# A change to a kernel

A Trainium2 kernel in raw Bass. Each change is traced through the code before it is run; then its result is given, and at the end why.

## The inputs

From the reference program:

~~~python
D_MODEL = 1024
BATCH = 1
SEQ = 1024
DEPTH = 2
DEC_BATCH = 8
DEC_SEQ = 1
PAST_LEN = 256
PAGE_SIZE = 128
MLSTM_HEADS = 4
MLSTM_DV = D_MODEL // 2 // MLSTM_HEADS
MLSTM_DK = MLSTM_DV // 2
MLSTM_CHUNK = 128
FOX_HEADS = 8
FOX_DH = D_MODEL // 2 // FOX_HEADS
Q_BLOCK = 128
RWKV_DH = 64
RWKV_HEADS = D_MODEL // RWKV_DH
RWKV_DECAY_RANK = 64
RWKV_A_RANK = 64
RWKV_G_RANK = 128
FFN_HIDDEN = -(-8 * D_MODEL // (3 * 256)) * 256
EPS = 1e-6
GN_EPS = 64e-5
IN_SIZES = (MLSTM_HEADS * MLSTM_DK, MLSTM_HEADS * MLSTM_DK, MLSTM_HEADS * MLSTM_DV, MLSTM_HEADS * MLSTM_DV,
            MLSTM_HEADS, MLSTM_HEADS, FOX_HEADS * FOX_DH, FOX_HEADS * FOX_DH, FOX_HEADS * FOX_DH, FOX_HEADS)
IN_COLS = sum(IN_SIZES)
MIX_WIDTH = MLSTM_HEADS * MLSTM_DV + FOX_HEADS * FOX_DH
kernel_name = 'mlstm_fox_rwkv7_hybrid_step'
~~~

The reference program's inputs, by name, type and shape:

~~~text
x_prompt: float32 [1, 1024, 1024]
x_sample: float32 [8, 1, 1024]
cache_fox_k: float32 [1, 20, 128, 8, 64]
cache_fox_v: float32 [1, 20, 128, 8, 64]
cache_fox_lf: float32 [1, 20, 128, 8]
state_mlstm_c: float32 [1, 8, 4, 64, 128]
state_mlstm_n: float32 [1, 8, 4, 64]
state_mlstm_m: float32 [1, 8, 4]
state_rwkv_s: float32 [1, 8, 16, 64, 64]
state_rwkv_shift: float32 [1, 8, 1024]
page_table: int32 [8, 2]
norm_g: float32 [2, 4, 1024]
hyb_w_in: float32 [1, 1024, 3088]
mlstm_i_bias: float32 [1, 4]
mlstm_f_bias: float32 [1, 4]
mlstm_out_g: float32 [1, 512]
fox_f_bias: float32 [1, 8]
hyb_w_out: float32 [1, 1024, 1024]
rwkv_mix: float32 [1, 6, 1024]
rwkv_w_r: float32 [1, 1024, 1024]
rwkv_w_k: float32 [1, 1024, 1024]
rwkv_w_v: float32 [1, 1024, 1024]
rwkv_w_o: float32 [1, 1024, 1024]
rwkv_w0: float32 [1, 1024]
rwkv_w1: float32 [1, 1024, 64]
rwkv_w2: float32 [1, 64, 1024]
rwkv_a0: float32 [1, 1024]
rwkv_a1: float32 [1, 1024, 64]
rwkv_a2: float32 [1, 64, 1024]
rwkv_g1: float32 [1, 1024, 128]
rwkv_g2: float32 [1, 128, 1024]
rwkv_k_k: float32 [1, 1024]
rwkv_k_a: float32 [1, 1024]
rwkv_r_k: float32 [1, 16, 64]
rwkv_ln_w: float32 [1, 1024]
rwkv_ln_b: float32 [1, 1024]
ffn_w_gate: float32 [2, 1024, 2816]
ffn_w_up: float32 [2, 1024, 2816]
ffn_w_down: float32 [2, 2816, 1024]
~~~

## The kernel

This version passes the check below. Parts that the changes do not touch are left out, as marked.

~~~python
import math
from contextlib import ExitStack
import numpy as np
import concourse.bass as bass
from concourse import mybir
F32 = mybir.dt.float32
F32R = mybir.dt.float32r
I32 = mybir.dt.int32
ALU = mybir.AluOpType
ACT = mybir.ActivationFunctionType
AX = mybir.AxisListType
P = 128
D = 1024
TP = 1024
NS = 8
T = TP + NS
KT = D // P
NCH = 3
CH = T // NCH
NT = TP // P
EPS = 1e-6
GN_EPS = 64e-5
HID = 2816
HT = HID // P
HG = 4
HGROUPS = HT // HG
HREST = HT - HG * HGROUPS
MH, DK, DV = 4, 64, 128
FH, DH = 8, 64
# ... lines 30 to 32 left out
START = 1
LN2 = math.log(2.0)
class Steps:
    def __init__(self, sem, names):
        self.sem, self.names = sem, list(names)
# ... lines 38 to 41 left out
    def chain(self, eng, ins, name, n=None):
        ins.then_inc(self.sem, 1)
        eng.wait_ge(self.sem, (self[name] if n is None else self.of(name, n)) + START)
class Order:
    def __init__(self, sem, names, ahead, first, end, items):
        self.sem, self.value, self.done = sem, {}, 0
# ... lines 48 to 57 left out
def decoder_step(nc, io):
    with ExitStack() as ctx:
# ... lines 60 to 68 left out
        def sem(name):
            sems.append(ctx.enter_context(nc.semaphore(name)))
            return sems[-1]
        def start(eng, part):
            for s in sems[part::5]:
                eng.sem_inc(s, START)
        def dram(name, shape):
            return nc.dram_tensor(name, shape, F32, kind="Internal").ap()
        ident = sb("ident", [P, P])
        ones = sb("ones", [P, P])
        base_xT = take(KT * T * 4)
        xT = nc.alloc_sbuf_tensor_at("xT", [P, KT, T], F32, offset=base_xT)
# ... lines 81 to 84 left out
        w_hi, w_lo = (nc.alloc_sbuf_tensor_at(n, [P, 2, KT, P], F32R, offset=slots[n]) for n in ("w_hi", "w_lo"))
# ... lines 86 to 106 left out
        gains = vecs[:, 0:64].rearrange("p (n k) -> p n k", k=KT)
        def vec(name, k):
            return vecs[:, VEC[name] + k:VEC[name] + k + 1]
        ROW = T * 4
        act_hi = at("hl", "act_hi", [P, KT, T], 0, F32R)
        act_lo = at("hl", "act_lo", [P, KT, T], KT * ROW, F32R)
        oT = at("o", "oT", [P, KT, T], 0)
        hid_hi = at("h", "hid_hi", [P, HG, T], 0, F32R)
        hid_lo = at("h", "hid_lo", [P, HG, T], HG * ROW, F32R)
        sq = at("s", "sq", [P, 2, T], 0)
        hf = at("s", "hf", [P, 2, T], 0)
        acc = at("s", "acc", [P, T], 2 * ROW)
        sg = at("s", "sg", [P, T], 2 * ROW)
        rstd = at("s", "rstd", [P, T], 3 * ROW)
        lnv = at("s", "lnv", [P, T], 4 * ROW)
        stage = at("s", "stage", [P, 2, T], 3 * ROW)
        PS = ctx.enter_context(nc.psum_tensor("PS", [P, 8, 512], F32))
# ... lines 124 to 131 left out
        w_split = [sem("w_split0"), sem("w_split1")]
        psum_full = [sem("psum_full0"), sem("psum_full1")]
        psum_free = [sem("psum_free0"), sem("psum_free1")]
        act_ready = sem("act_ready")
        hf_ready, hi_ready = sem("hf_ready"), sem("hi_ready")
        sq_ready, sq_used, ss_ready, ln_ready, rstd_ready = (
            sem(s) for s in ("sq_ready", "sq_used", "ss_ready", "ln_ready", "rstd_ready"))
        x_ready = sem("x_ready")
# ... lines 140 to 142 left out
        hid_hi_ready, hid_ready = sem("hid_hi_ready"), sem("hid_ready")
# ... lines 144 to 147 left out
        plan = {}
# ... lines 149 to 166 left out
        def setup_gpsimd(pool):
            pool.memset(w_raw[:, :, :, :], 0.0).then_inc(setup_done, 1)
            pool.memset(ident[:, :], 0.0).then_inc(setup_done, 1)
            pool.memset(ones[:, :], 1.0).then_inc(setup_done, 1)
# ... lines 171 to 198 left out
        def load_x_tensor(pe):
            pe.wait_ge(setup_done, 8 + START)
            for t in range(NT):
                pe.wait_ge(x_loaded[t * XP // NT], 16 + START)
                for half in range(2):
                    if t >= 2:
                        pe.wait_ge(xt_free[half], t - 1 + START)
# ... lines 206 to 208 left out
                    mm.then_inc(xt_full[half], 1)
# ... lines 210 to 219 left out
            nc.tensor.transpose(PS[:, 5, P:172], vec_in[0:44, 1, :], ident[0:44, 0:44]).then_inc(vec_full, 1)
        def spread_tensor(pe, b):
            n = NT // 2
            pe.wait_ge(x_squared, (n if b == 0 else NT + 1) + START)
            for t in range(n):
                mm = nc.tensor.matmul(PS[:, 6 + b, P * t:P * t + P], ss_col[:, n * b + t:n * b + t + 1].broadcast_to([P, P]), ident[:, :],
                                      start=True, stop=True)
            if b:
                mm = nc.tensor.matmul(PS[:, 4, 0:NS], ss_col[0:NS, NT:NT + 1].broadcast_to([NS, P]), ident[0:NS, 0:NS],
                                      start=True, stop=True)
            mm.then_inc(ss_spread[b], 1)
        def x_copy(eng_copy, half, t):
            src = PS[:, 2 * (t % 2) + half, :].rearrange("p (k n) -> p k n", k=4)
            return eng_copy(xT[:, 4 * half:4 * half + 4, P * t:P * t + P], src)
        def load_x_scalar(act):
# ... lines 235 to 241 left out
            for t in range(NT):
# ... lines 243 to 249 left out
                x_copy(nc.scalar.copy, 0, t).then_inc(xt_free[0], 1)
# ... lines 251 to 253 left out
            half_rstd(0, slice(0, TP // 2), PS[:, 6, :])
            act.wait_ge(xt_full[0], NT + 1 + START)
            nc.scalar.copy(xT[:, :, TP:T], PS[:, 0, 0:KT * NS].rearrange("p (k n) -> p k n", k=KT)).then_inc(xt_free[0], 1)
            half_rstd(1, slice(TP // 2, TP), PS[:, 7, :])
            half_rstd(1, slice(TP, T), PS[:, 4, 0:NS])
            act.wait_ge(x_ln, 3 + START)
            nc.scalar.activation(rstd[:, :], lnv[:, :], ACT.Exp, scale=-0.5).then_inc(rstd_ready, 1)
# ... lines 261 to 263 left out
                x_copy(nc.vector.tensor_copy, 1, t).then_inc(xt_free[1], 1)
            dve.wait_ge(vec_full, 1 + START)
            nc.vector.tensor_copy(vecs[:, :], PS[:, 5, 0:172]).then_inc(gain_in, 1)
            dve.wait_ge(xt_free[0], NT + 1 + START)
            dve.wait_ge(xt_free[1], NT + START)
        SUMMED_ON_TENSOR = (2, 4, 6)
# ... lines 270 to 279 stand in the diff
            g = KT * (n - 1) + k
            if g >= 2:
                act.wait_ge(sq_used, g - 1 + START)
            return nc.scalar.activation(squares(n, k) if len(src.shape) == 2 else chunks(squares(n, k)), src, ACT.Square).then_inc(sq_ready, 1)
        def rstd_scalar(act, n):
            nc.scalar.preload_act_table_set("natural_log_exp_and_others")
            sum_ready(act, n)
            nc.scalar.activation(chunks(lnv[:, :]), PS[:, 5:8, 0:CH] if n in DEFERRED else banks(0), ACT.Ln, bias=EPS_C, scale=1.0 / D).then_inc(ln_ready, 1)
            act.wait_ge(ln_ready, n + START)
            nc.scalar.activation(rstd[:, :], lnv[:, :], ACT.Exp, scale=-0.5).then_inc(rstd_ready, 1)
# ... lines 290 to 294 left out
        def sum_vector(dve, n, k):
            g = KT * (n - 1) + k
            dve.wait_ge(sq_ready, g + 1 + START)
            if k == 0:
                nc.vector.tensor_copy(acc[:, :], sq[:, k % 2, :]).then_inc(sq_used, 1)
            else:
# ... lines 301 to 307 stand in the diff
                pe.wait_ge(ln_ready, n - 1 + START)
                for k in range(KT):
                    pe.wait_ge(sq_ready, KT * (n - 1) + k + 1 + START)
                    for c in range(NCH):
# ... lines 312 to 321 stand in the diff
            for k in range(KT + 1):
                if k < KT:
                    if k >= 2:
                        dve.wait_ge(act_ready, KT * r + k - 1 + START)
                    make(k).then_inc(hf_ready, 1)
                if k >= 1:
                    dve.wait_ge(hf_ready, KT * made(r) + k + START)
                    dve.wait_ge(hi_ready, KT * r + k + START)
                    nc.vector.tensor_tensor(act_lo[:, k - 1, :], hf[:, (k - 1) % 2, :],
                                            act_hi[:, k - 1, :].bitcast(F32), ALU.subtract).then_inc(act_ready, 1)
        def split_scalar(act, r):
            for k in range(KT):
                act.wait_ge(hf_ready, KT * made(r) + k + 1 + START)
                nc.scalar.copy(act_hi[:, k, :], hf[:, k % 2, :]).then_inc(hi_ready, 1)
        def normed(dve, n):
            dve.wait_ge(rstd_ready, n + 1 + START)
            dve.wait_ge(gain_in, 1 + START)
            return lambda k: nc.vector.scalar_tensor_tensor(hf[:, k % 2, :], xT[:, k, :], gains[:, n, k:k + 1],
                                                            rstd[:, :], ALU.mult, ALU.mult)
        add_t = sem("add_t")
        def add_normed_vector(dve, n, m):
            dve.wait_ge(rstd_ready, n + 1 + START)
            if n == 5:
                dve.wait_ge(x_back, 16 + START)
            for k in range(KT + 1):
                if k < KT:
                    if k >= 2:
                        dve.wait_ge(x_ready, KT * m + k - 1 + START)
                    nc.vector.scalar_tensor_tensor(hf[:, k % 2, :], oT[:, k, :], gains[:, n, k:k + 1], rstd[:, :],
                                                   ALU.mult, ALU.mult).then_inc(add_t, 1)
                if k >= 1:
                    dve.wait_ge(add_t, KT * m + k + START)
                    nc.vector.tensor_tensor(xT[:, k - 1, :], xT[:, k - 1, :], hf[:, (k - 1) % 2, :],
                                            ALU.add).then_inc(x_ready, 1)
        def add_split_vector(dve, n, m, r):
            dve.wait_ge(rstd_ready, n + 1 + START)
            if n == 5:
                dve.wait_ge(x_back, 16 + START)
            for k in range(KT + 2):
                if k < KT:
                    if k >= 2:
                        dve.wait_ge(x_ready, KT * m + k - 1 + START)
                    nc.vector.scalar_tensor_tensor(hf[:, k % 2, :], oT[:, k, :], gains[:, n, k:k + 1], rstd[:, :],
                                                   ALU.mult, ALU.mult).then_inc(add_t, 1)
                if 1 <= k <= KT:
                    dve.wait_ge(add_t, KT * m + k + START)
                    nc.vector.tensor_tensor(xT[:, k - 1, :], xT[:, k - 1, :], hf[:, (k - 1) % 2, :],
                                            ALU.add).then_inc(x_ready, 1)
# ... lines 370 to 373 left out
        def gain_split_scalar(act, n, m):
            for k in range(KT):
                act.wait_ge(x_ready, KT * m + k + 1 + START)
                nc.scalar.activation(act_hi[:, k, :], xT[:, k, :], ACT.Identity, scale=gains[:, n, k:k + 1]).then_inc(hi_ready, 1)
                square_scalar(act, n, k, xT[:, k, :])
            rstd_scalar(act, n)
        def load_w(sp, u, k, src, dst=None):
            sp.wait_ge(w_split[u], k + START)
            sp.dma_start(w_raw[:, u, 0:src.shape[1], :] if dst is None else dst, src).then_inc(w_loaded[u], 16)
        def split_w(pool, u, k, kts, hi_count):
            pool.wait_ge(w_loaded[u], 16 * (k + 1) + START)
            pool.wait_ge(psum_full[u], k + START)
            pool.sem_inc(w_turn, 1)
            nc.gpsimd.tensor_copy(w_hi[:, u, 0:kts, :], w_raw[:, u, 0:kts, :]).then_inc(w_hi_done, 1)
            pool.wait_ge(w_hi_done, hi_count + START)
            nc.gpsimd.tensor_tensor(w_lo[:, u, 0:kts, :], w_raw[:, u, 0:kts, :],
                                    w_hi[:, u, 0:kts, :].bitcast(F32), ALU.subtract).then_inc(w_split[u], 1)
# ... lines 391 to 395 left out
        def tile_products(pe, u, k, hi, lo, kts, ready, ready_base):
            pe.wait_ge(w_split[u], k + 1 + START)
            pe.wait_ge(psum_free[u], k + START)
            for kt in range(kts):
                pe.wait_ge(ready, ready_base + kt + 1 + START)
# ... lines 401 to 404 left out
            mm.then_inc(psum_full[u], 1)
# ... lines 406 to 410 left out
        def load_pairs(sp, name, pairs, w, c0=0, k_off=0):
# ... lines 412 to 415 left out
        def store_scalar(act, name, pairs, dst, row0, s0, func=ACT.Copy, k_off=0):
            k0, k1 = plan[name][0] + k_off, plan[name][1] + k_off
            with act.Fori(0, pairs) as i:
                for u, k in ((0, k0), (1, k1)):
                    act.wait_ge(psum_full[u], k + i + 1 + START)
                    act.wait_ge(stored[u], (i + s0) * 16 + START)
                    nc.scalar.activation(chunks(stage[:, u, :]), banks(u), func).then_inc(psum_free[u], 1)
                    act.wait_ge(psum_free[u], k + i + 1 + START)
                    act.dma_start(dst[bass.ds(i * (2 * P) + (row0 + P * u), P), :], stage[:, u, :]).then_inc(stored[u], 16)
        def keep_scalar(act, name, n, r):
            act.wait_ge(act_ready, KT * (r + 1) + START)
            for j in range(KT):
                u = j % 2
                k = plan[name][u] + j // 2
                act.wait_ge(psum_full[u], k + 1 + START)
                square_scalar(act, n, j, banks(u))
                nc.scalar.copy(chunks(oT[:, j, :]), banks(u)).then_inc(psum_free[u], 1)
# ... lines 433 to 436 left out
        def ffn_groups(eng, body):
            with eng.Fori(0, HGROUPS) as g:
                body(g, HG)
            body(HGROUPS, HREST)
        def ffn_sync(sp, l):
            name = f"ffn{l}"
            k0, k1 = plan[name]
            wg, wu, wd = ffn_weights(l)
            def body(g, n):
                with sp.Fori(0, n) as i:
                    load_w(sp, 0, g * 8 + (i + k0), wg[:, :, bass.ds(g * (HG * P) + i * P, P)])
                    load_w(sp, 1, g * 8 + (i + k1), wu[:, :, bass.ds(g * (HG * P) + i * P, P)])
                with sp.Fori(0, KT // 2) as i:
                    for u, k in ((0, k0), (1, k1)):
                        load_w(sp, u, g * 8 + (i + (k + n)), wd[:, bass.ds(g * HG, n), bass.ds(i * (2 * P) + P * u, P)])
            ffn_groups(sp, body)
        def ffn_gpsimd(pool, l):
            k0, k1 = plan[f"ffn{l}"]
            def body(g, n):
                for count, kts, off in ((n, KT, 0), (KT // 2, n, n)):
                    with pool.Fori(0, count) as i:
# ... lines 458 to 460 left out
        def ffn_tensor(pe, l, r, norm):
            k0, k1 = plan[f"ffn{l}"]
            def first_gate():
                pe.wait_ge(ln_ready, norm - 1 + START)
                pe.wait_ge(w_split[0], k0 + 1 + START)
                pe.wait_ge(psum_free[0], k0 + START)
                pe.wait_ge(psum_free[1], k1 + START)
                for kt in range(KT):
                    pe.wait_ge(sq_ready, KT * (norm - 1) + kt + 1 + START)
                    for c in range(NCH):
                        mm = nc.tensor.matmul(PS[:, 5 + c, 0:CH], ones[:, :], squares(norm, kt)[:, CH * c:CH * c + CH], start=(kt == 0), stop=(kt == KT - 1))
                    mm.then_inc(sq_used, 1)
                    pe.wait_ge(act_ready, KT * r + kt + 1 + START)
                    for c in range(NCH):
                        for part, (w, x) in enumerate(((w_hi, act_hi), (w_hi, act_lo), (w_lo, act_hi))):
                            mm = nc.tensor.matmul(PS[:, c, 0:CH], w[:, 0, kt, :], x[:, kt, CH * c:CH * c + CH],
                                                  start=(kt == 0 and part == 0), stop=(kt == KT - 1 and part == 2))
                mm.then_inc(psum_full[0], 1)
                pe.wait_ge(ln_ready, norm + START)
                tile_products(pe, 1, k1, act_hi, act_lo, KT, act_ready, KT * r)
            def body(g, n, done=0):
# ... lines 482 to 490 stand in the diff
                body(g, HG)
            body(HGROUPS, HREST)
        def ffn_scalar(act, l, n):
            k0, k1 = plan[f"ffn{l}"]
            h0 = l * HT
            def body(g, count):
                with act.Fori(0, count) as i:
                    act.wait_ge(psum_free[0], g * 8 + (i + (k0 + 1)) + START)
                    act.wait_ge(hid_ready, g * HG + (i + h0) + START)
                    nc.scalar.activation(sg[:, :], hf[:, 1, :], ACT.Silu).then_inc(sg_ready, 1)
                    act.wait_ge(psum_free[1], g * 8 + (i + (k1 + 1)) + START)
                    nc.scalar.copy(hid_hi[:, bass.ds(i, 1), :], hf[:, 0:1, :]).then_inc(hid_hi_ready, 1)
            ffn_groups(act, body)
            act.wait_ge(hid_ready, (l + 1) * HT + START)
            for j in range(KT):
                act.wait_ge(psum_free[j % 2], HGROUPS * 8 + (k0, k1)[j % 2] + HREST + j // 2 + 1 + START)
                square_scalar(act, n, j, oT[:, j, :])
            rstd_scalar(act, n)
        def ffn_vector(dve, l, m, norm):
            k0, k1 = plan[f"ffn{l}"]
            h0 = l * HT
            dve.wait_ge(act_ready, KT * (m + 1) + START)
            nc.vector.memset(oT[:, :, :], 0.0).then_inc(o_zero, 1)
            dve.wait_ge(o_zero, l + 1 + START)
            dve.wait_ge(rstd_ready, norm + START)
            def body(g, n):
                with dve.Fori(0, n) as i:
                    dve.wait_ge(psum_full[0], g * 8 + (i + (k0 + 1)) + START)
                    dve.wait_ge(sg_ready, g * HG + (i + h0) + START)
                    nc.vector.tensor_tensor(chunks(hf[:, 1, :]), banks(0), chunks(rstd[:, :]), ALU.mult).then_inc(psum_free[0], 1)
                    dve.wait_ge(sg_ready, g * HG + (i + (h0 + 1)) + START)
                    nc.vector.tensor_tensor(sg[:, :], sg[:, :], rstd[:, :], ALU.mult).then_inc(sg_scaled, 1)
                    dve.wait_ge(sg_scaled, g * HG + (i + (h0 + 1)) + START)
                    dve.wait_ge(psum_full[1], g * 8 + (i + (k1 + 1)) + START)
                    nc.vector.tensor_tensor(chunks(hf[:, 0, :]), banks(1), chunks(sg[:, :]), ALU.mult).then_inc(psum_free[1], 1)
                    dve.wait_ge(hid_hi_ready, g * HG + (i + (h0 + 1)) + START)
                    nc.vector.tensor_tensor(hid_lo[:, bass.ds(i, 1), :], hf[:, 0:1, :],
                                            hid_hi[:, bass.ds(i, 1), :].bitcast(F32), ALU.subtract).then_inc(hid_ready, 1)
                if n == HREST:
                    return
                with dve.Fori(0, KT // 2) as i:
                    for u, k in ((0, k0), (1, k1)):
                        dve.wait_ge(psum_full[u], g * 8 + (i + (k + n + 1)) + START)
                        tile = oT[:, bass.ds(2 * i + u, 1), :].rearrange("p o (c n) -> p (o c) n", c=NCH)
                        nc.vector.tensor_tensor(tile, banks(u), tile, ALU.add).then_inc(psum_free[u], 1)
            ffn_groups(dve, body)
            for j in range(KT):
                dve.wait_ge(psum_full[j % 2], HGROUPS * 8 + (k0, k1)[j % 2] + HREST + j // 2 + 1 + START)
# ... lines 539 to 545 stand in the diff
        lfs = dram("lfs", [2, MH, NS])
        g_ig, g_lf, g_ff, g_t0, g_t1, g_b, g_M, g_wi = (
            at("h", n, [FH, T], i * ROW) for i, n in enumerate(("g_ig", "g_lf", "g_ff", "g_t0", "g_t1", "g_b", "g_M", "g_wi")))
        pack = at("o", "pack", [96, TP], 0)
        cols = at("o", "cols", [P, NT, 96], 4096)
        fresh = at("o", "fresh", [FH, TP], 7168)
# ... lines 552 to 598 left out
        def gates_cols_tensor(pe):
# ... lines 600 to 605 left out
            nc.tensor.transpose(PS[0:NS, 7, 384:384 + FH], g_ff[:, TP:T], ident[0:FH, 0:FH]).then_inc(cols_full, 1)
        def gates_scalar(act):
            row = lambda ap: ap.rearrange("p (c n) -> p c n", c=NCH)
            act.wait_ge(bias_in, 48 + START)
            act.wait_ge(psum_full[0], 1 + START)
            GA.chain(act, nc.scalar.activation(row(g_ig[0:MH, :]), PS[0:MH, 0:3, 0:CH], ACT.Identity, bias=bias_i[:, :]), "ig")
            GA.chain(act, nc.scalar.copy(row(g_t0[0:MH, :]), PS[32:32 + MH, 0:3, 0:CH]), "mf")
            nc.scalar.copy(row(g_ff[:, :]), PS[64:64 + FH, 0:3, 0:CH]).then_inc(psum_free[0], 1)
            act.wait_ge(psum_free[0], 1 + START)
# ... lines 615 to 666 left out
        def proj_stored(eng, *tiles):
            for u in range(2):
                last = [t for t in tiles if t % 2 == u]
                if last:
                    eng.wait_ge(stored[u], 16 * (max(last) // 2 + 1) + START)
# ... lines 672 to 735 left out
        d_page = [nc.alloc_sbuf_tensor_at(f"d_page{i}", [P, FH * DH], F32, offset=slots["w_hi" if i < 4 else "w_lo"] + 2048 * (i % 4)) for i in range(8)]
# ... lines 737 to 750 left out
        def ml_free(eng, name):
            r = MT.names.index(name)
            if r >= 2 and "." not in MT.names[r - 2]:
                owner = EV if MT.names[r - 2] in EV.names else EA
                eng.wait_ge(owner.sem, owner[MT.names[r - 2]] + START)
            elif r >= 2:
# ... lines 757 to 759 left out
                eng.wait_ge(owner.sem, owner[kept] + START)
            else:
                eng.wait_ge(cols_done, 3 + START)
# ... lines 763 to 803 left out
        def sample_tensor(pe, x):
# ... lines 805 to 819 left out
            if x == 30:
                ml_free(pe, "HM")
                pe.wait_ge(EV.sem, EV["hn"] + START)
                nc.tensor.transpose(PS[:, ml_bank("HM"), 0:BH], d_hn[:, :], ident[0:BH, 0:BH]).then_inc(MT.sem, 1)
        def sample_scalar(act, x):
            if x in (2, 3, 4):
                act.wait_ge(MT.sem, MT[f"X{x - 2}"] + START)
                nc.scalar.copy(d_tm1[:, 512 * (x - 2):512 * (x - 1)], PS[0:NS, ml_bank(f"X{x - 2}"), :]).then_inc(EA.sem, 1)
            if x == 12:
                act.wait_ge(MT.sem, MT["REP"] + START)
                nc.scalar.copy(d_rep[:, :], PS[:, ml_bank("REP"), 0:DV + 3]).then_inc(EA.sem, 1)
# ... lines 831 to 840 left out
        def sample_vector(dve, x):
            c = lambda ins, name: EV.chain(dve, ins, name)
            tt, ts, stt = nc.vector.tensor_tensor, nc.vector.tensor_scalar, nc.vector.scalar_tensor_tensor
# ... lines 844 to 1456 left out
        def fox_vector(dve):
# ... lines 1458 to 1474 left out
            def sample(j):
                c = lambda ins, name: FV.chain(dve, ins, name)
                tt, ts, stt = nc.vector.tensor_tensor, nc.vector.tensor_scalar, nc.vector.scalar_tensor_tensor
# ... lines 1478 to 1556 left out
        RW = {n: i * D for i, n in enumerate("rkvsag")}
# ... lines 1558 to 1578 left out
        def act_free(eng, n, k):
# ... lines 1580 to 1582 left out
            elif k == KT - 1:
                u, count = (0, 1) if n < 3 else (1, 4)
# ... lines 1585 to 1619 left out
        def mixes_sync(sp):
# ... lines 1621 to 1629 left out
            for i, rows in enumerate((slice(0, 4), slice(4, KT))):
                sp.dma_start(xkeep[:, rows.start * T:rows.stop * T], xT[:, rows, :].rearrange("p k t -> p (k t)")).then_inc(x_kept[i], 16)
            k0, k1 = plan["a_g"]
            load_w(sp, 0, k0, kt_of("rwkv_g1"))
            sp.wait_ge(w_split[1], k1 + START)
# ... lines 1635 to 1664 left out
        def mixes_tensor(pe):
            def tile(n, u, k, full, also=lambda kt: None):
                pe.wait_ge(w_split[u], k + 1 + START)
                pe.wait_ge(psum_free[u], k + START)
                for kt in range(KT):
                    pe.wait_ge(act_ready, KT * (R0 + n) + kt + 1 + START)
# ... lines 1671 to 1674 left out
                    mm.then_inc(full if kt == KT - 1 else act_used, 1)
                    also(kt)
            def second(n, j):
                rows = LORA[n][2]
                hi, lo = (g2_hi[:, j, :], g2_lo[:, j, :]) if n == 2 else (w_hi[rows, 1, j, :], w_lo[rows, 1, j, :])
                if j == 0:
# ... lines 1681 to 1683 left out
                    else:
                        pe.wait_ge(w_split[1], plan["a_wa"][1] + 1 + START)
                        pe.wait_ge(psum_free[1], plan["a_wa"][1] + START)
# ... lines 1687 to 1718 left out
        def mixes_scalar(act):
            def hi(n, ks):
                for k in ks:
# ... lines 1722 to 1724 left out
                    nc.scalar.copy(act_hi[:, k, :], hf[:, k % 2, :]).then_inc(hi_ready, 1)
            def first(n):
# ... lines 1727 to 1731 left out
                else:
                    act.wait_ge(psum_full[0], k0 + 1 + START)
                if n == 2:
                    act.wait_ge(lora_ready, 2 + START)
                done, count = (lora_free, 1) if n == 0 else (psum_free[0], k0 + 1)
                nc.scalar.activation(chunks(lora[:, :])[rows], PS[rows, 0:3, 0:CH], func).then_inc(done, 1)
                act.wait_ge(done, count + START)
            def rounded(n):
# ... lines 1740 to 1745 left out
                nc.scalar.copy(lora_hi[rows, :], lora[rows, :]).then_inc(lora_hi_ready, 1)
            def keep(n, j):
# ... lines 1748 to 1762 left out
                if n == 1 and j == KT - 1:
                    act.sem_inc(psum_full[1], 1)
                    act.sem_inc(psum_free[1], 1)
            def store(n, u, i, k, row):
                act.wait_ge(psum_full[u], k + i + 1 + START)
                act.wait_ge(stored[u], (i + (S0 + 4 * (n - 3))) * 16 + START)
                nc.scalar.copy(chunks(stage[:, u, :]), banks(u)).then_inc(psum_free[u], 1)
                act.wait_ge(psum_free[u], k + i + 1 + START)
# ... lines 1771 to 1807 left out
        def mixes_vector(dve):
            h0, a0 = KT * made(R0), KT * R0
            for g in range(KT * len(MIXES) + 1):
# ... lines 1811 to 1818 left out
                if g >= 1:
# ... lines 1820 to 1824 left out
                    nc.vector.tensor_tensor(act_lo[:, k, :], hf[:, k % 2, :], act_hi[:, k, :].bitcast(F32), ALU.subtract).then_inc(act_ready, 1)
# ... lines 1826 to 1836 left out
        half = lambda e: slice(DH * e, DH * e + DH)
# ... lines 1838 to 1900 left out
        GM = Steps(sem("b_masks"), [f"bd{m}{x}" for m in (2, 4, 8, 16, 32, 64) for x in "ab"] + ["strict"] + [f"{x}{m}" for m in (1, 2, 4, 8, 16) for x in ("lev", "up")]
                   + "incl cen ones reset S".split())
        VM = Steps(sem("b_ic_done"), "i0 l0 l1 l2 l3 l4 cen oka".split())
        quad = lambda i: slice(32 * i, 32 * i + 32)
        item = lambda n: (n // NG, n % NG)
        wide = lambda ap: ap.rearrange("p q t -> p (q t)")
        bank = lambda b: PS[:, b, :].rearrange("p (q t) -> p q t", q=GP)
# ... lines 1908 to 1916 left out
        def scan_sync(sp):
# ... lines 1918 to 1923 left out
            for k in range(-4, ITEMS + 1):
                n, o = k + 4, k - 1
                if n < ITEMS:
                    c, g = item(n)
                    part = lambda name: tile(rw[RW[name] + W4 * g:RW[name] + W4 * g + W4, P * c:P * c + P])
# ... lines 1929 to 1931 left out
                    for name in "skar":
                        sp.dma_start(f_in[name][:, n % 2, :, :], part(name)).then_inc(in_a[n % 2], 16)
# ... lines 1934 to 1936 left out
                    for name in "vg":
                        sp.dma_start(f_in[name][:, n % 2, :, :], part(name)).then_inc(in_b[n % 2], 16)
                if n == 1:
                    sp.wait_ge(SC["region"], 1 + START)
                    for name in "rkavsg":
                        sp.dma_start(z_in[name][:, :, :], tile(rw[RW[name]:RW[name] + D, TP:T])).then_inc(SC["z_in"], 16)
# ... lines 1943 to 1949 stand in the diff
                            sp.dma_start(e_all[64 * kb + 32 * (q // 2):64 * kb + 32 * (q // 2) + 32, :, 32 * (q % 2):32 * (q % 2) + 32],
                                         e_tr[32 * q:32 * q + 32, :, kb, :]).then_inc(e_rows_in, 16)
                if k == ITEMS - 1:
                    sp.wait_ge(QV.sem, QV[f"s2.{VP - 1}"] + START)
                    for j in range(4):
# ... lines 1955 to 1975 left out
        def blocks_gpsimd(pool):
            for i in range(NZ):
                pool.wait_ge(z_out[i], 16 * 24 // NZ + START)
            for m in (2, 4, 8, 16, 32, 64):
                view = d_bd[m][:, :].rearrange("p (q i) -> p q i", i=m)
                GM.chain(pool, pool.affine_select(out=view, in_=ones[:, :].rearrange("p (q i) -> p q i", i=m), compare_op=ALU.is_ge, fill=0.0,
# ... lines 1982 to 1984 left out
            GM.chain(pool, pool.affine_select(out=m_strict[:, :], in_=ones[:, :], compare_op=ALU.is_ge, fill=0.0,
                                              base=-1, pattern=[[1, P]], channel_multiplier=-1), "strict")
        def levels_gpsimd(pool):
# ... lines 1988 to 1991 left out
            GM.chain(pool, pool.affine_select(out=m_incl[:, :], in_=ones[:, :], compare_op=ALU.is_ge, fill=0.0,
                                              base=0, pattern=[[1, P]], channel_multiplier=-1), "incl")
            GM.chain(pool, nc.gpsimd.tensor_scalar(m_cen[:, :], m_bd64[:, :], -1.0 / DH, None, ALU.mult), "cen")
            GM.chain(pool, pool.memset(m_reset[:, :, :], 1.0), "ones")
            GM.chain(pool, pool.memset(m_reset[:, :, 0:1], 0.0), "reset")
        def masks_vector(dve):
            tt, ts = nc.vector.tensor_tensor, nc.vector.tensor_scalar
# ... lines 1999 to 2004 left out
        def scan_gpsimd(pool):
            tt = nc.gpsimd.tensor_tensor
            for u in range(2):
                pool.wait_ge(psum_full[u], plan["out1"][u] + START)
# ... lines 2009 to 2067 left out
        def scan_tensor(pe):
# ... lines 2069 to 2092 left out
            for u in range(2):
                pe.wait_ge(psum_free[u], plan["out1"][u] + START)
# ... lines 2095 to 2104 left out
                        pe.wait_ge(BV.sem, BV.of("S", n - 1))
# ... lines 2106 to 2260 left out
            pe.wait_ge(BV.sem, BV.of("S", ITEMS - 1))
# ... lines 2262 to 2265 left out
        def scan_scalar(act):
# ... lines 2267 to 2269 left out
            for k in range(-2, ITEMS + 1):
# ... lines 2271 to 2273 left out
                def keep_T(m):
                    of = s if m == 2 else i
                    act.wait_ge(BP.sem, BP.of(f"pT{m}", of))
                    nc.scalar.copy(wide(i_T[:, :, :]), PS[:, 2, 0:32 * GH]).then_inc(BA.sem, BA.turn(f"t{m}", of))
# ... lines 2278 to 2335 left out
                if live_s:
                    act.wait_ge(BP.sem, BP.of("ptV", s))
                    nc.scalar.copy(t_V[:, s % 3, :], PS[:, 4, :]).then_inc(BA.sem, BA.turn("tV", s))
# ... lines 2339 to 2344 left out
                    nc.scalar.copy(g_N[:, x, :, :], two_banks(0)).then_inc(BA.sem, BA.turn("n", s))
                if live_i:
                    act.wait_ge(BP.sem, BP.of("pT32", i))
                    nc.scalar.copy(wide(i_T[:, :, :]), PS[:, 2, 0:32 * GH]).then_inc(BA.sem, BA.turn("t32", i))
                if live_s:
                    act.wait_ge(BP.sem, BP.of("ptB", s))
                    nc.scalar.copy(t_B[:, x, :], PS[:, 4, :]).then_inc(BA.sem, BA.turn("tB", s))
                if live_i:
                    act.wait_ge(BP.sem, BP.of("pX32", i))
                    act.wait_ge(BG.sem, BG.of("diag", i))
                    nc.scalar.copy(i_Xa[quad(1), :, quad(0)], PS[quad(1), 3, 0:32 * GH].rearrange("p (h t) -> p h t", t=32)).then_inc(BA.sem, BA.turn("w21", i))
# ... lines 2356 to 2359 left out
                    nc.scalar.copy(wide(i_T64[half(1), :, :]), PS[half(1), 2, :]).then_inc(BA.sem, BA.turn("t64", i))
                if live_n:
# ... lines 2362 to 2364 left out
                    nc.scalar.copy(q_y[:, :, :], bank(5)).then_inc(BA.sem, BA.turn("y", n))
                if live_s:
# ... lines 2367 to 2373 left out
                    nc.scalar.copy(t_K[:, x, :], PS[:, 4, :]).then_inc(BA.sem, BA.turn("tK", s))
                    keep_T(2)
                    act.wait_ge(BP.sem, BP.of("pRK", s))
                    nc.scalar.copy(g_RK[:, x, :, :], two_banks(0)).then_inc(BA.sem, BA.turn("rkc", s))
            for g in range(NG):
                act.wait_ge(SC["s_turned"], g + 1 + START)
                nc.scalar.copy(s_kept[g], PS[0:DH, 6 + g, :]).then_inc(SC["s_copied"], 1)
# ... lines 2381 to 2426 left out
        def scan_vector(dve):
            tt, ts, stt = nc.vector.tensor_tensor, nc.vector.tensor_scalar, nc.vector.scalar_tensor_tensor
            column = lambda ap: ap.rearrange("p (q o) -> p q o", o=1)
            dve.wait_ge(SC["region"], 1 + START)
            for k in range(-2, ITEMS + 1):
# ... lines 2432 to 2442 left out
                if live_s:
# ... lines 2444 to 2448 left out
                    ts(column(c_mid[:, s % 4, :]), f_cs[:, :, P - 1:P], 0.5, None, ALU.mult).then_inc(BV.sem, BV.turn("mid", s))
# ... lines 2450 to 2464 left out
                if k == 1:
                    dve.wait_ge(ZT.sem, ZT["ss"] + START)
                    ts(z_ns[:, :, :], PS[:, 4, 0:8 * NS].rearrange("p (k t) -> p k t", t=NS), 1e-24, None, ALU.max).then_inc(ZV.sem, 1)
# ... lines 2468 to 2489 left out
                if live_s:
                    dve.wait_ge(BP.sem, BP.of("pkk", s))
                    ts(f_ns[:, :, :], bank(4), 1e-24, None, ALU.max).then_inc(BV.sem, BV.turn("ss", s))
# ... lines 2493 to 2519 left out
                    tt(new, new, column(c_D[:, n % 2, :]).broadcast_to([P, GP, DH]), ALU.mult).then_inc(BV.sem, BV.turn("S", n))
# ... lines 2521 to 2550 left out
                    tt(g_RB[:, x, :, :], two_banks(0), every(m_incl, GH), ALU.mult).then_inc(BV.sem, BV.turn("rb", s))
                if live_i:
                    dve.wait_ge(BP.sem, BP.of("pX64", i))
                    nc.vector.tensor_copy(i_XT[half(0), :, DH:P], PS[half(0), 3, :].rearrange("p (h t) -> p h t", t=DH)).then_inc(BV.sem, BV.turn("tr", i))
        y_out = at("h", "y_out", [P, NT, D], 0)
# ... lines 2556 to 2583 stand in the diff
                    sp.dma_start(io["y_sample"][:, 0, :], ys_out[:, :]).then_inc(y_stored, 16)
            sp.wait_ge(y_stored, 16 * (NT + 1) + START)
            sp.wait_ge(sh_stored, 32 + START)
        block = ctx.enter_context(nc.Block())
        @block.sync
        def _(sp):
# ... lines 2590 to 2605 left out
            sp.dma_start(xT[:, :, :].rearrange("p k t -> p (k t)"), xkeep[:, :]).then_inc(x_back, 16)
# ... lines 2607 to 2647 left out
        def _(act):
# ... lines 2649 to 2657 left out
            ffn_scalar(act, 0, 3)
            stats_scalar(act, 4, xT, lambda eng, k: eng.wait_ge(x_ready, 1 * KT + k + 1 + START))
            shift_scalar(act)
            mixes_scalar(act)
            scan_scalar(act)
            mix_split_scalar(act, 9, 1)
# ... lines 2664 to 2670 stand in the diff
            load_x_vector(dve)
            split_vector(dve, 0, normed(dve, 0))
            gates_vector(dve)
            gates_cols_vector(dve)
            hybrid_vector(dve)
            fox_vector(dve)
# ... lines 2677 to 2679 left out
            ffn_vector(dve, 0, 2, 3)
            add_normed_vector(dve, 3, 1)
            shift_vector(dve)
            mixes_vector(dve)
            scan_vector(dve)
            mix_split_vector(dve, 9, 1)
# ... lines 2686 to 2693 stand in the diff
    'rwkv_w_o', 'rwkv_w0', 'rwkv_w1', 'rwkv_w2', 'rwkv_a0', 'rwkv_a1', 'rwkv_a2', 'rwkv_g1', 'rwkv_g2',
    'rwkv_k_k', 'rwkv_k_a', 'rwkv_r_k', 'rwkv_ln_w', 'rwkv_ln_b', 'ffn_w_gate', 'ffn_w_up', 'ffn_w_down']
_OUTS = [('y_prompt', (1, 1024, 1024)), ('y_sample', (8, 1, 1024)), ('p_fox_k', (1, 1, 1024, 8, 64)),
    ('p_fox_v', (1, 1, 1024, 8, 64)), ('p_fox_lf', (1, 1, 1024, 8)), ('p_mlstm_c', (1, 1, 4, 64, 128)),
    ('p_mlstm_n', (1, 1, 4, 64)), ('p_mlstm_m', (1, 1, 4)), ('p_rwkv_s', (1, 1, 16, 64, 64)),
# ... lines 2699 to 2701 left out
def kernel(**inputs):
# ... lines 2703 to 2712 left out
    for i, (name, shape) in enumerate(_OUTS):
# ... lines 2714 to 2717 left out
~~~

## The check

Each version is built for the chip and then run in the instruction-level simulator with its race detector on. The run must end, and the outputs must be finite and agree with the reference within bounds. A version can fail by a data race, a semaphore race, a deadlock, NaN or inf, wrong values, a read of memory that it has not written, or a refusal by the build. The simulator fills memory that was never written with NaN and refuses most reads of bytes that still belong to an earlier tile.

## Change 1, to the kernel above

~~~diff
--- before.py
+++ after.py
@@ -270,10 +270,7 @@
         DEFERRED = (2, 6)
         sg_ready, sg_scaled = sem("gate_silu"), sem("gate_scaled")
         def sum_ready(eng, n):
-            if n in SUMMED_ON_TENSOR:
-                eng.wait_ge(sq_used, KT * n + START)
-            else:
-                eng.wait_ge(ss_ready, sum(x not in SUMMED_ON_TENSOR for x in range(1, n + 1)) + START)
+            eng.wait_ge(sq_used, KT * n + START)
         def squares(n, k):
             return (acc, lnv)[k % 2][:, :] if n in SUMMED_ON_TENSOR else sq[:, k % 2, :]
         def square_scalar(act, n, k, src):
@@ -301,7 +298,7 @@
                 dve.wait_ge(sq_used, g + START)
                 nc.vector.tensor_tensor(acc[:, :], acc[:, :], sq[:, k % 2, :], ALU.add).then_inc(sq_used, 1)
         def stats_vector(dve, n):
-            for k in range(KT):
+            for k in range(KT - 1):
                 sum_vector(dve, n, k)
         def stats_tensor(pe, n):
             if n in SUMMED_ON_TENSOR:
@@ -312,10 +309,15 @@
                         mm = nc.tensor.matmul(PS[:, c, 0:CH], ones[:, :], squares(n, k)[:, CH * c:CH * c + CH], start=(k == 0), stop=(k == KT - 1))
                     mm.then_inc(sq_used, 1)
                 return
-            pe.wait_ge(sq_used, KT * n + START)
+            pe.wait_ge(sq_used, KT * n - 1 + START)
+            layer = plan[f"ffn{n // 4}"][0]
+            pe.wait_ge(psum_free[0], layer + (8 * HGROUPS + HREST + 4 if n % 4 == 3 else 0) + START)
             for c in range(NCH):
-                mm = nc.tensor.matmul(PS[:, c, 0:CH], ones[:, :], acc[:, CH * c:CH * c + CH], start=True, stop=True)
-            mm.then_inc(ss_ready, 1)
+                nc.tensor.matmul(PS[:, c, 0:CH], ones[:, :], acc[:, CH * c:CH * c + CH], start=True, stop=False)
+            pe.wait_ge(sq_ready, KT * n + START)
+            for c in range(NCH):
+                mm = nc.tensor.matmul(PS[:, c, 0:CH], ones[:, :], squares(n, KT - 1)[:, CH * c:CH * c + CH], start=False, stop=True)
+            mm.then_inc(sq_used, 1)
         def made(r):
             return r - (r > 1) - (r > 2) - (r > 9) - (r > 10)
         def split_vector(dve, r, make):
@@ -482,9 +484,24 @@
                 with pe.Fori(done, n) as i:
                     for u, k in ((0, k0), (1, k1)):
                         tile_products(pe, u, g * 8 + (i + k), act_hi, act_lo, KT, act_ready, KT * r)
-                with pe.Fori(0, KT // 2) as i:
+                if n == HREST:
+                    down_pair(g, n)
+                with pe.Fori(1 if n == HREST else 0, KT // 2) as i:
                     for u, k in ((0, k0), (1, k1)):
                         tile_products(pe, u, g * 8 + (i + (k + n)), hid_hi, hid_lo, n, hid_ready, g * HG + l * HT)
+            def down_pair(g, n):
+                for u, k in ((0, k0), (1, k1)):
+                    pe.wait_ge(w_split[u], g * 8 + k + n + 1 + START)
+                    pe.wait_ge(psum_free[u], g * 8 + k + n + START)
+                for kt in range(n):
+                    pe.wait_ge(hid_ready, g * HG + l * HT + kt + 1 + START)
+                    for u in range(2):
+                        for c in range(NCH):
+                            for part, (w, x) in enumerate(((w_hi, hid_hi), (w_hi, hid_lo), (w_lo, hid_hi))):
+                                mm = nc.tensor.matmul(PS[:, 3 * u + c, 0:CH], w[:, u, kt, :], x[:, kt, CH * c:CH * c + CH],
+                                                      start=(kt == 0 and part == 0), stop=(kt == n - 1 and part == 2))
+                        if kt == n - 1:
+                            mm.then_inc(psum_full[u], 1)
             first_gate()
             body(0, HG, 1)
             with pe.Fori(1, HGROUPS) as g:
@@ -539,7 +556,6 @@
                 nc.vector.tensor_tensor(chunks(oT[:, j, :]), banks(j % 2), chunks(oT[:, j, :]), ALU.add).then_inc(psum_free[j % 2], 1)
                 if j:
                     sum_vector(dve, norm, j - 1)
-            sum_vector(dve, norm, KT - 1)
         mix = dram("mix", [D, T])
         mrow = dram("mrow", [2, MH, TP])
         frow = dram("frow", [FH, TP])
@@ -1943,7 +1959,7 @@
                 if k == 1:
                     for j in range(4):
                         sp.dma_start(e_S[32 * j:32 * j + 32, :, :], state_rows(io["state_rwkv_s"], j)).then_inc(e_S_in, 16)
-                if k == 5:
+                if k == 4:
                     sp.wait_ge(ZV.sem, ZV["tr"] + START)
                     for q in range(4):
                         for kb in range(2):
@@ -2556,28 +2572,52 @@
         ys_out = at("s", "ys_out", [NS, D], 0)
         y_full, y_free = [sem("y_full0"), sem("y_full1")], [sem("y_free0"), sem("y_free1")]
         y_stored = sem("y_stored")
+        y_term, y_made = sem("y_term"), sem("y_made")
+        Y_PARTS = (slice(0, TP // 2), slice(TP // 2, T))
+        def y_part(t):
+            return 0 if t < NT // 2 else 1
+        y_free_last = sem("y_free_last")
+        def y_copied(half, t):
+            return (y_free_last, t - NT // 2 + 1) if half == 1 and t >= NT // 2 else (y_free[half], t + 1)
+        def y_freed(eng, half, t):
+            s, count = y_copied(half, t)
+            eng.wait_ge(s, count + START)
+        def y_vector(dve):
+            dve.wait_ge(rstd_ready, 8 + START)
+            for p, cols in enumerate(Y_PARTS):
+                for k in range(KT + 1):
+                    q = KT * p + k
+                    if k < KT:
+                        if q >= 2:
+                            dve.wait_ge(y_made, q - 1 + START)
+                        nc.vector.scalar_tensor_tensor(hf[:, q % 2, cols], oT[:, k, cols], gains[:, 7, k:k + 1], rstd[:, cols],
+                                                       ALU.mult, ALU.mult).then_inc(y_term, 1)
+                    if k >= 1:
+                        dve.wait_ge(y_term, q + START)
+                        nc.vector.tensor_tensor(xT[:, k - 1, cols], xT[:, k - 1, cols], hf[:, (q - 1) % 2, cols], ALU.add).then_inc(y_made, 1)
         def y_tensor(pe):
-            pe.wait_ge(x_ready, 4 * KT + START)
+            pe.wait_ge(ln_ready, 7 + START)
             for t in range(NT + 1):
+                pe.wait_ge(y_made, KT * (y_part(t) + 1) + START)
                 for half in range(2):
-                    if t >= 1:
-                        pe.wait_ge(y_free[half], t + START)
+                    if t >= 2:
+                        y_freed(pe, half, t - 2)
                     n = P if t < NT else NS
                     for k in range(4):
-                        mm = nc.tensor.transpose(PS[0:n, half, P * k:P * k + P], xT[:, 4 * half + k, P * t:P * t + n], ident[:, :])
+                        mm = nc.tensor.transpose(PS[0:n, 2 * (t % 2) + half, P * k:P * k + P], xT[:, 4 * half + k, P * t:P * t + n], ident[:, :])
                     mm.then_inc(y_full[half], 1)
-        def y_copy(eng, half, copy):
-            eng.wait_ge(x_ready, 4 * KT + START)
-            for t in range(NT + 1):
-                eng.wait_ge(y_full[half], t + 1 + START)
-                if t < NT:
-                    copy(y_out[:, t, 512 * half:512 * half + 512], PS[:, half, :]).then_inc(y_free[half], 1)
-                else:
-                    copy(ys_out[:, 512 * half:512 * half + 512], PS[0:NS, half, :]).then_inc(y_free[half], 1)
+        def y_copy(eng, halves, copy, ts):
+            for t in ts:
+                for half in halves(t):
+                    eng.wait_ge(y_full[half], t + 1 + START)
+                    if t < NT:
+                        copy(y_out[:, t, 512 * half:512 * half + 512], PS[:, 2 * (t % 2) + half, :]).then_inc(y_copied(half, t)[0], 1)
+                    else:
+                        copy(ys_out[:, 512 * half:512 * half + 512], PS[0:NS, 2 * (t % 2) + half, :]).then_inc(y_copied(half, t)[0], 1)
         def y_sync(sp):
             for t in range(NT + 1):
                 for half in range(2):
-                    sp.wait_ge(y_free[half], t + 1 + START)
+                    y_freed(sp, half, t)
                 if t < NT:
                     sp.dma_start(io["y_prompt"][0, P * t:P * t + P, :], y_out[:, t, :]).then_inc(y_stored, 16)
                 else:
@@ -2664,7 +2704,7 @@
             keep_scalar(act, "out1", 5, 9)
             gain_split_scalar(act, 6, 2)
             ffn_scalar(act, 1, 7)
-            y_copy(act, 0, nc.scalar.copy)
+            y_copy(act, lambda t: (0, 1) if t < NT // 2 else (0,), nc.scalar.copy, range(NT + 1))
         @block.vector
         def _(dve):
             start(dve, 4)
@@ -2686,8 +2726,8 @@
             stats_vector(dve, 5)
             add_split_vector(dve, 5, 2, 10)
             ffn_vector(dve, 1, 10, 7)
-            add_normed_vector(dve, 7, 3)
-            y_copy(dve, 1, nc.vector.tensor_copy)
+            y_vector(dve)
+            y_copy(dve, lambda t: (1,), nc.vector.tensor_copy, range(NT // 2, NT + 1))
 _INS = ['x_prompt', 'x_sample', 'cache_fox_k', 'cache_fox_v', 'cache_fox_lf', 'state_mlstm_c', 'state_mlstm_n',
     'state_mlstm_m', 'state_rwkv_s', 'state_rwkv_shift', 'page_table', 'norm_g', 'hyb_w_in', 'mlstm_i_bias',
     'mlstm_f_bias', 'mlstm_out_g', 'fox_f_bias', 'hyb_w_out', 'rwkv_mix', 'rwkv_w_r', 'rwkv_w_k', 'rwkv_w_v',
~~~

### Trace

1. The hunks, in order.
- `sum_ready`: every norm now waits `sq_used >= KT*n` instead of `ss_ready` for the odd norms.
- `stats_vector`: seven squares summed instead of eight.
- `stats_tensor`: the ones-by-acc matmul opens banks 0-2 and a second matmul adds square 7 from `sq[:,1,:]`; new wait on `psum_free[0]`; increment moved to `sq_used`.
- `ffn_tensor`: `down_pair` interleaves the first two down tiles of the last group, in banks 0-5.
- `ffn_vector`: the last `sum_vector` is dropped.
- `scan_sync`: the `e_all` DMAs move from k=5 to k=4.
- Output: new `y_vector`, semaphores `y_term`, `y_made`, `y_free_last`; transposes alternate over banks 0-3; copies are redistributed.
- Calls on ACT and DVE adapted.

2. Do the counts on `sq_used` still add up? For odd n, `sum_vector` adds 7 (k=0..6) and the matmul adds 1, so 8. For even n, the tensor paths add 8. After n=1 the value is 8, after n=2 it is 16, after n=7 it is 56. Each wait `KT*n` is therefore exact.

3. Can two engines' increments satisfy one wait on `sq_used`? PE's single increment for n=3 comes after `sq_used >= 23`, the last of DVE's seven. DVE's first increment for n=3 follows `sq_ready >= 17`, a square that ACT issues after `rstd_scalar(act, 2)` waited for 16. ACT's k=7 square waits g-1=22, met by DVE alone. The increments are ordered in a chain.

4. Is `acc` or `sq[:,1,:]` overwritten while PE reads it? `squares(7)` for odd n is `sq[:,1,:]`, the same bytes as `hf[:,1,:]`. DVE's next `hf` writes, in `add_split_vector`, `add_normed_vector` and `y_vector`, wait `rstd_ready >= n+1`. That Exp follows Ln, which follows `sq_used >= KT*n`, the increment of PE's last matmul. Any ACT writes of `acc` and `lnv` by squares of n+1 come after the same wait in ACT's own stream. The dropped DVE wait on `sq_ready` is covered by the same chain.

5. Are banks 0-2 free when the first matmul starts? For n=3 the wait is `plan["ffn0"][0]` + 8*5+2+4 = +46. Frees on u=0 are five groups of 4+4, then 2+4, so 46, matching `ffn_scalar`'s own `HGROUPS * 8 + k0 + HREST + j // 2 + 1` at j=6. For n=1 the wait is the base of ffn0; `keep_scalar` frees `plan[name][0]+4` tiles at j=6. The plan table is left out, but `first_gate` uses the same base. ACT's square of bank 0 precedes the freeing copy, and the Trainium skill calls ScalarE's queue strict FIFO.

6. Does the accumulation work? `start=True` covers banks 0, 1, 2 in turn, then `start=False` adds in each. The PSUM page states that a matmul without `first_mm` adds where the bit is set, and the clear is confined to one bank; no other PE work stands between. The next writer waits `ln_ready`: `first_gate` for norm-1, `stats_tensor` for n-1, `y_tensor` for 7. Ln is the reader of banks 0-2, so that closes it.

7. Could the wait deadlock? For n=1, ACT's squares need DVE's sums up to k=5, DVE needs `sq_ready`, and neither needs PE's new matmul. For n=7, DVE adds j, frees the bank, sums j-1; at j=7 it sums 6, the seventh. PE then proceeds. No cycle.

8. `down_pair`, g=5, n=2. Waits: `w_split[u] >= 40+k+3`, `psum_free[u] >= 40+k+2`. These equal `tile_products` at i=0. The pool's u=1 split needs `psum_full[1] >= 42+k1`, the up tile of i=1, already issued. The hid waits are 20+22l+1 and +2. Increments: at kt=1 u=0 finishes its three banks and increments, then u=1. The remaining loop starts at 1, so each u gives 4 down tiles. DVE reads banks 0-2 after `psum_full[0]` while PE writes 3-5: separate banks. `start` is raised once per bank. Other groups have n=4, so keep the old path. The definition of `banks` is left out; `first_gate` needing `psum_free[1]` before bank 5 fits 3-5 for u=1.

9. `y_vector`, by hand. Part 0: q=0 writes slot 0; q=1 writes slot 1, then add 0 waits `y_term >= 1`. q=2 waits `y_made >= 1`. At k=8 add 7 waits `y_term >= 8`. Part 1, k=0: q=8 waits `y_made >= 7`, seven adds done, slot 0 free. k=1: q=9 waits 8, add waits `y_term >= 9`. End: q=16, `y_term >= 16`, `y_made` = 16. Every `y_term` and `y_made` wait is met by earlier DVE issues.

10. `y_tensor`: t=0..3 needs `y_made >= 8` and reads columns 0-511; t=4..8 needs 16 and reads 512-1031. DVE's later adds touch only 512-1031 while PE reads the first half. Disjoint bytes.

11. Bank reuse: t=2 reuses banks 0,1 after frees of t=0; t=5, half 1 waits t=3: `y_free[1] >= 4`, by ACT; t=6, half 1 waits t=4: `y_free_last >= 1`, by DVE; t=8 waits `y_free_last >= 3`. Apart from the START increment made by `start`, each semaphore has a single incrementing engine. Banks 3-5 were last read by DVE at j=7, which ACT waited for through `psum_free[1]` before Ln 7, hence `ln_ready >= 7` suffices for bank 3.

12. `ys_out` lies on `hf` slot 0. Its copies follow `y_full` for t=8, which follows `y_made >= 16`, so the last read of `hf` is done. `y_out` lies on hid; the last hid readers are PE's own matmuls before `y_full` and DVE instructions before `y_made`. ACT may thus write y_out during part 1, which reads only oT, xT, hf, rstd and gains.

13. Does ACT or DVE block in the copies? DVE finishes all of part 1 before any copy, and ACT alone drains t=0..3. `y_sync` uses `y_freed` for both halves. No wait in the new code on the removed `x_ready` counts remains.

14. `e_all` at k=4: the `ZV["tr"]` wait still stands, so its source is written. Loads for item 8 are issued before it in that iteration. Where DVE makes `tr` and what earlier held `e_all` are left out, so overwriting order cannot be settled from the printed lines.

15. Weighing: no fault follows from the printed code. The riskiest new access is the PE read of `sq[:,1,:]` after DVE stopped tracking it; `sum_ready`'s `sq_used >= KT*n` before Ln closes it. The moved `e_all` DMAs leave a residual risk of a race or stall. The forecast is a pass.

Verdict before the run: it passes the check (chance of passing: 77 in 100).

### Result

The version passed the check.

## Why change 1 passed

A near version failed with a data race:

~~~text
PsumBankConflict: PSUM bank conflict (core 0): PE WRITE(PS) and the earlier Activation READ(PS) both use PSUM bank 0, partitions 0-31, and nothing orders them: the earlier instruction is Activation instruction #373 and engine PE is only synchronized with Activation instructions through #372.
Prior Instruction I-19782 : ACT TensorCopy out=[dt.float32@oT_59_set+6192:[[8256, 128], [1, 1032]]] in=[dt.float32@PS_set:[[4096, 128], [512, 3], [1, 344]]]  update:S[psum_free0]++1
[cut]
~~~

From that version to this one:

~~~diff
--- before.py
+++ after.py
@@ -311,4 +311,6 @@
                 return
             pe.wait_ge(sq_used, KT * n - 1 + START)
+            layer = plan[f"ffn{n // 4}"][0]
+            pe.wait_ge(psum_free[0], layer + (8 * HGROUPS + HREST + 4 if n % 4 == 3 else 0) + START)
             for c in range(NCH):
                 nc.tensor.matmul(PS[:, c, 0:CH], ones[:, :], acc[:, CH * c:CH * c + CH], start=True, stop=False)
~~~

The opening matmuls of `stats_tensor` are the tightest place. They now start on `sq_used >= KT*n - 1`, so seven sums are enough. The seventh sum needs only ACT's square of tile 6. In `keep_scalar` the copy `nc.scalar.copy(chunks(oT[:, j, :]), banks(u))` comes after that square and still reads bank 0.

The near version stopped exactly there. Its offset 6192 is 6 × 1032, so the blamed read is the copy of tile j=6, and PE was synchronized through #372 (likely the j=6 square) but not #373. The message does not name the norm; n=1 fits, since only `keep_scalar` copies PSUM to `oT` on ACT there and it runs first for n=1. The earlier code's wait for all `KT*n` sums included tile 7's square, which ACT issues after that copy.

The passing version adds `pe.wait_ge(psum_free[0], layer + (...) + START)`. The copy itself increments `psum_free[0]`, so its completion is ordered before the write. For n=3 and n=7 the count is 40+2+4 = 46 above the layer's base.

The deciding rule is the message's: PE's write and ACT's read of one bank must be ordered. The PSUM page states the same rule per bank and quadrant. The chip was not run.

The trace in hindsight. The forecast was right. Step 5 decided it: it asked whether banks 0-2 are free, recounted 46, and named the freeing copy at j=6, which is the copy in the near version's message. Step 15 ranked the read of `sq[:,1,:]` as riskiest, while the near version broke at the bank that step 5 had closed. Step 5 rested on the left-out `plan` table for n=1 and left n=5 to the same form; step 8 rested on the left-out `banks`; step 14 left its order open. The pass settles these for the simulator only.

To carry over. When a PE accumulation is started before its last input, check that its earlier wait still covers the last engine read of those PSUM banks, and not only the instruction queued just before that read.
